# A change to a kernel

A Trainium2 kernel in raw Bass. Each change is traced through the code before it is run; then its result is given, and at the end why.

## The inputs

From the reference program:

~~~python
D_MODEL = 1024
BATCH = 1
SEQ = 256
DEPTH = 1
HEAD_DIM = D_MODEL // 16
GLA_HEADS = 4
GLA_DK = HEAD_DIM // 2
GLA_DV = HEAD_DIM
GLA_GATE_RANK = 16
GLA_GATE_TAU = 16.0
GLA_CHUNK = 64
CONV_CH = 4 * HEAD_DIM
CONV_GROUPS = 4
CONV_WIDTH = 31
DIFF_HEADS = 4
DIFF_D = HEAD_DIM
Q_BLOCK = 128
D_MIX = GLA_HEADS * GLA_DV + CONV_CH + DIFF_HEADS * 2 * DIFF_D
IN_SPLITS = (GLA_HEADS * GLA_DK, GLA_HEADS * GLA_DK, GLA_HEADS * GLA_DV, GLA_GATE_RANK,
             GLA_HEADS * GLA_DV, 2 * CONV_CH, DIFF_HEADS * 2 * DIFF_D,
             DIFF_HEADS * 2 * DIFF_D, DIFF_HEADS * 2 * DIFF_D)
N_IN = sum(IN_SPLITS)
N_GROUPS = 4
EXPERTS_PER_GROUP = 4
N_EXPERTS = N_GROUPS * EXPERTS_PER_GROUP
TOP_K = 2
D_EXPERT = D_MODEL // 4
EPS = 1e-6
DEPTH_2 = 2
HEAD_DIM_2 = D_MODEL // 16
NSA_HEADS = 8
NSA_KV_GROUPS = 2
FOX_HEADS = 4
MOBA_HEADS = 4
MIX_WIDTH = (NSA_HEADS + FOX_HEADS + MOBA_HEADS) * HEAD_DIM_2
ROPE_DIM = HEAD_DIM_2 // 4
ROPE_THETA = 500000.0
CMP_LEN = 32
def setup_inputs(seed=0):
    out = dict(first_inputs(seed))
    for name, value in second_inputs(seed + 1).items():
        if name != "x":
            out[name + "_2"] = value
    return out
def setup_inputs(seed=0):
    import zlib
    import numpy as np
    out = dict(_drawn_inputs(seed))
    spreads = {}
    factors = {'gla_norm_g': 5.258,
     'conv_norm_g': 5.446,
     'conv_norm_b': 8.0,
     'diff_qnorm_g': 2.752,
     'diff_knorm_g': 2.942,
     'diff_lq2': 8.0,
     'diff_subln_g': 2.906,
     'router_group_b': 6.696,
     'router_expert_b': 7.85,
     'norm_g_2': 3.64,
     'b_ada_2': 6.119,
     'fox_fbias_2': 64.0,
     'cmp_pos_2': 7.072}
    for name, (base, spread) in spreads.items():
        noise = np.random.default_rng([zlib.crc32(name.encode()), seed]).standard_normal(out[name].shape)
        drawn = base * np.exp(spread * noise) if base else spread * noise
        out[name] = __import__('jax').numpy.asarray(drawn.astype(out[name].dtype))
    for name, factor in factors.items():
        out[name] = (out[name] * factor).astype(out[name].dtype)
    return out
~~~

## The kernel

This version passes the check below. Parts that the changes do not touch are left out, as marked.

~~~python
from contextlib import ExitStack
import numpy as np
import concourse.bass as bass
from concourse import mybir
ALU = mybir.AluOpType
ACT = mybir.ActivationFunctionType
F32 = mybir.dt.float32
F32R = mybir.dt.float32r
I32 = mybir.dt.int32
X = mybir.AxisListType.X
D = 1024
EPS = 1e-6
UW = 2048
# ... lines 14 to 20 left out
ROWS = [("glang", 64), ("cng", 256), ("cnb", 256), ("qn", 64), ("kn", 64), ("lq1", 64), ("lk1", 64),
# ... lines 22 to 28 left out
COFF, NCOL = offsets(COLS)
ROFF, NROW = offsets(ROWS)
# ... lines 31 to 33 left out
class Queues:
# ... lines 35 to 37 left out
        self.last = {}
# ... lines 39 to 55 left out
        if chain and eng in self.last:
            add(self.last[eng])
        self.q[eng].append((fn, flat, tok))
        self.last[eng] = tok
        return tok
    def dma(self, eng, fn, sem, waits=()):
        flat = []
        def add(w):
            if w is None:
                return
            if isinstance(w, Tok):
                w.used = True
                flat.append(w)
            else:
                for v in w:
                    add(v)
        add(waits)
        n = self.dma_count.get(id(sem), 0) + 16
        self.dma_count[id(sem)] = n
        tok = Tok("dma", sem, n)
        self.q[eng].append((lambda e: fn(e).then_inc(sem, 16), flat, None))
        return tok
# ... lines 78 to 98 left out
class Build:
    def __init__(self, nc, io, order, dry, stage, dbg):
        self.nc, self.io, self.order, self.dry = nc, io, order, dry
# ... lines 102 to 111 left out
    def tt(self, out, a, b, op, w=(), chain=True):
        return self.dve(lambda e: e.tensor_tensor(out, a, b, op), w, chain)
    def ptt(self, out, a, b, op, w=()):
        return self.pool(lambda e: e.tensor_tensor(out, a, b, op), w, False)
    def ts(self, out, a, s1, op0, s2=None, op1=None, w=(), chain=True):
        if op1 is None:
            return self.dve(lambda e: e.tensor_scalar(out, a, s1, None, op0), w, chain)
        return self.dve(lambda e: e.tensor_scalar(out, a, s1, s2, op0, op1), w, chain)
    def cp(self, out, a, w=(), chain=True):
        return self.dve(lambda e: e.tensor_copy(out, a), w, chain)
    def acopy(self, out, a, w=(), chain=True, scale=1.0):
        return self.act(lambda e: e.activation(out, a, ACT.Copy, scale=scale), w, chain)
    def af(self, out, a, f, w=(), chain=True, **kw):
        return self.act(lambda e: e.activation(out, a, f, **kw), w, chain)
    def mm(self, out, lhsT, rhs, start, stop, w=()):
        return self.pe(lambda e: e.matmul(out, lhsT, rhs, start=start, stop=stop), w)
    def tr(self, out, in_, w=()):
        ident = self.ident[0:in_.shape[0], 0:in_.shape[0]]
        return self.pe(lambda e: e.transpose(out, in_, ident), [w, self.cw])
# ... lines 131 to 134 left out
    def load(self, n):
        key, width = self.order[n]
        slot = n % NRAW
        raw = self.raw[:, slot, 0:width]
        src = self.io["wu"][n, :, 0:width]
# ... lines 140 to 142 left out
    def split(self, n):
        key, width = self.order[n]
# ... lines 145 to 147 left out
        hi, lo = self.whi[:, m, 0:width], self.wlo[:, m, 0:width]
        th = self.acopy(hi, raw, [self.loaded[n], self.splfree[m]], chain=False)
# ... lines 150 to 153 left out
    def take(self, key, width=UW, split=True):
# ... lines 155 to 164 left out
    def ahead(self, n):
        total = n + 1 if self.dry else len(self.order)
        k = max(self.nload, n)
        while self.nload < min(n + NRAW, total):
            if self.nload - NRAW >= 0 and self.rawfree[self.nload % NRAW] is None:
# ... lines 170 to 172 left out
        while self.nahead < min(n + NSPL, total, self.nload):
            if self.order_split[self.nahead]:
                if self.nsplit >= NSPL and self.splfree[self.nsplit % NSPL] is None:
# ... lines 176 to 178 left out
            while self.nload < min(n + NRAW, total) and self.rawfree[self.nload % NRAW] is not None:
                self.load(self.nload)
                self.nload += 1
        assert self.nahead > n, (n, self.nahead, self.nload)
    def give(self, n, tok):
        if self.order_split[n]:
# ... lines 185 to 191 stand in the diff
        for i, kt in enumerate(kts):
            wh = self.whi[:, m, off + i * step:off + i * step + width]
            wl = self.wlo[:, m, off + i * step:off + i * step + width]
# ... lines 195 to 201 stand in the diff
    def up(self, name, j, hT, hw, first):
        n1 = self.take((name, "a", j))
        self.acc_a = n1
        outs = []
        m1, th1, tl1 = self.ready[n1]
        hi, lo = hT
        ab = []
        def tile(n, f, bank, w):
            m, th, tl = self.ready[n]
# ... lines 211 to 224 stand in the diff
        done = []
# ... lines 226 to 232 stand in the diff
    def hidden(self, f, ta, tb, hi, lo, free, gate=None, gw=None):
        r = self.hr % 4
        self.hr += 1
        s, p = self.sil[:, r, :], self.prd[:, r, :]
        t1 = self.af(s, self.ps[:, 4 + f, 0:256], ACT.Silu, [ta, self.silfree[r]], chain=False)
        self.bfree[4 + f] = t1
        late = self.modlate if f == 1 else None
        if gate is not None:
            t0 = self.tt(p, self.ps[:, 6 + f, 0:256], gate, ALU.mult, [tb, gw, self.silfree[r]], chain=False)
            self.bfree[6 + f] = [t0, late]
            t2 = self.tt(p, p, s, ALU.mult, [t1, t0], chain=False)
        else:
            t2 = self.tt(p, self.ps[:, 6 + f, 0:256], s, ALU.mult, [tb, t1, self.silfree[r]], chain=False)
            self.bfree[6 + f] = [t2, late]
        t3 = self.acopy(hi, p, [t2, free], chain=False)
        t4 = self.tt(lo, p, hi.bitcast(F32), ALU.subtract, [t3, free], chain=False)
        self.silfree[r] = [t3, t4]
        return [t3, t4]
    def rstd(self, out, ss, n, w):
        m = ss.shape[-1]
# ... lines 253 to 298 stand in the diff
        n = len(srcs)
        src = self.ps[0:srcs[0].shape[-1], b, 0:n * 128]
        if scale is not None:
            e = self.ts(dst, src, scale, ALU.mult, w=[tk, free], chain=False)
        elif eng == "act":
            e = self.acopy(dst, src, [tk, free], chain=False)
        else:
            e = self.cp(dst, src, [tk, free], chain=False)
        self.bfree[b] = e
        return e
    def attention(self, heads, vd, scale, w, emit, extra=None):
        G = 2
        n = len(heads)
        st = {}
        def scores(g):
            r = g % 2
            toks = []
            for i in range(G):
                qT, kT, V = heads[g * G + i]
                b = 2 * r + i
                bank = self.ps[:, b, :]
                m = [(bank[:, 0:128], qT[:, 0:128], kT[:, 0:128], 0, 0, 128),
                     (bank[:, 128:384], qT[:, 128:256], kT[:, 0:256], 1, 0, 256)]
                for (o, q_, k_, qt, k0, kn) in m:
                    first = self.mm(o, q_, k_, True, extra is None, [w, self.bfree[b]])
# ... lines 324 to 327 left out
            S = self.asb[:, r, :, :]
            ps2 = self.ps[:, 2 * r:2 * r + 2, 0:384]
            mask = self.mask[:, :].unsqueeze(1).to_broadcast([128, 2, 384])
            if scale is None:
                ta = self.tt(S, ps2, mask, ALU.add, [toks, self.asfree[r]])
            else:
                ta = self.tt(S, ps2, mask, ALU.add, [toks, self.asfree[r]])
# ... lines 335 to 341 left out
            for i in range(G):
                for t in range(2):
                    a, z = (0, 128) if t == 0 else (128, 384)
                    te.append(self.af(P[:, i, a:z], S[:, i, a:z], ACT.Exp, [t3, self.apfree[r], self.arfree[r]], chain=False,
                                      scale=scale, bias=self.anm[:, r, t, i:i + 1],
# ... lines 347 to 349 left out
            tr = self.dve(lambda e: e.reciprocal(self.ari[:, r, :, :], self.ars[:, r, :, :]), [te, self.aifree[r]], chain=False)
            self.arfree[r] = tr
            st[g] = (te, tr)
        def values(g):
            r = g % 2
            te, tr = st[g]
# ... lines 356 to 380 left out
            last = []
# ... lines 382 to 387 left out
            return last
# ... lines 389 to 398 left out
    def to_T(self, src, w):
        es, last = [], None
        for kp in range(4):
            b = kp
            for k in range(2):
                kt = 2 * kp + k
                for t in range(2):
                    o = self.ps[:, b, k * 256 + t * 128:k * 256 + t * 128 + 128]
                    last = self.tr(o, src[:, t, kt * 128:kt * 128 + 128], [w, self.bfree[b]])
            dst = self.xnT[:, 2 * kp:2 * kp + 2, :].rearrange("p a b -> p (a b)")
# ... lines 409 to 422 stand in the diff
            bt = [None, None]
            for half in range(2):
# ... lines 425 to 432 stand in the diff
                self.bfree[b] = evac(c, t, self.ps[:, b, 0:width], width, bt[t])
            if self.nada < self.adagoal:
                self.fill(2)
                self.flush(keep=1)
        return bt[1]
    def group_norm(self, y, ng, gs, sq, st, w):
        self.tt(sq, y, y, ALU.mult, w)
        t = self.dve(lambda e: e.tensor_reduce(st, sq, X, ALU.add), chain=True)
        r = self.rstd(st, st, gs, [t])
        return self.tt(y, y, st.unsqueeze(2).to_broadcast([128, ng, gs]), ALU.mult, [r])
    def negabs(self, out, a, w):
        return self.dve(lambda e: e.scalar_tensor_tensor(out, a, -1.0, a, ALU.mult, ALU.min), w, True)
    def log_sigmoid(self, z, a, w):
        self.negabs(a, z, w)
        t = self.Q.last["dve"]
        self.af(a, a, ACT.Exp, [t])
        t = self.af(a, a, ACT.Ln, bias=1.0)
        self.ts(z, z, 0.0, ALU.min)
        return self.tt(z, z, a, ALU.subtract, [t])
    def first_mixer(self):
# ... lines 453 to 458 stand in the diff
                e = self.acopy(pj[:, t, c:c + width], bank, [tk], chain=False)
            else:
                e = self.cp(pj[:, t, c:c + width], bank, [tk], chain=False)
            pw.append(e)
            return e
        last = self.proj_cb(("w_in", 0), 2832, (self.hhi, self.hlo), hs, evac)
        self.hfree = last
# ... lines 466 to 475 left out
        st = self.att(4, [128, 2, 3, 128])
        glr = self.att(8, [16, 256])
        tq = self.T4(qk[:, 0, :], [pj[:, 0, 0:128], pj[:, 1, 0:128]], [pw, last], scale=float(32 ** -0.5), b=4)
        tk_ = self.T4(qk[:, 1, :], [pj[:, 0, 128:256], pj[:, 1, 128:256]], [pw, last], b=5)
# ... lines 480 to 483 left out
        self.bfree[7] = t
# ... lines 485 to 495 left out
        t1 = self.tt(qe, ke, qk[:, 0, :].unsqueeze(1).to_broadcast([128, 8, 256]), ALU.mult, [t, tq])
        t2 = self.tt(ke, ke, qk[:, 1, :].unsqueeze(1).to_broadcast([128, 8, 256]), ALU.mult, [t, t1, tk_])
# ... lines 498 to 500 left out
        for h in range(4):
            P = slice(32 * h, 32 * h + 32)
            r = h % 2
            b01 = self.ps[:, 4 + r, 0:128]
            t = self.mm(b01, ke[P, 0, 0:128], qe[P, 0, 128:256], True, True, [t1, t2, self.bfree[4 + r]])
            e1 = self.acopy(st[:, r, 1, :], b01, [t, stf[r]], chain=False)
            self.bfree[4 + r] = e1
            ev = [e1]
            for blk in range(2):
                B = slice(128 * blk, 128 * blk + 128)
                for l in range(8):
                    bank = 2 * blk + l // 4
                    oo = self.ps[:, bank, (l % 4) * 128:(l % 4) * 128 + 128]
                    if l < 7:
                        a_, b_ = ke[P, l + 1, B], qe[P, l + 1, B]
                    else:
# ... lines 517 to 523 stand in the diff
                ev.append(self.dve(lambda e, dst=dst, ms=ms: e.tensor_reduce(dst, ms, X, ALU.add), [stf[r]], True))
            v = [pj[:, t_, 256 + 64 * h:320 + 64 * h] for t_ in range(2)]
            self.mm(ob[:, h, :], st[:, r, 0, :], v[0], True, True, [ev, self.bfree[6]])
            self.mm(ob[:, 4 + h, :], st[:, r, 1, :], v[0], True, False)
            stf[r] = t = self.mm(ob[:, 4 + h, :], st[:, r, 2, :], v[1], False, True)
# ... lines 529 to 531 left out
        self.bfree[6] = t
        self.group_norm(o, 8, 64, osq, self.st[:, 16:24], [t])
        t = self.tt(o, o, self.row("glang").unsqueeze(1).to_broadcast([128, 8, 64]), ALU.mult, [cw])
        tz = self.af(osq, pj[:, :, 528:784], ACT.Silu, [t])
        for t_ in range(2):
# ... lines 537 to 540 left out
        dg = sc(9, [128, 4, 128])
# ... lines 542 to 566 left out
        for t_ in range(2):
# ... lines 568 to 570 left out
        bk = self.ps[:, 2, :].rearrange("p (a b) -> p a b", b=64)
        mu = self.st[:, 24:32]
        t = self.cp(y, bk, [t])
        self.bfree[2] = t
# ... lines 575 to 598 left out
        for t_ in range(2):
# ... lines 600 to 610 left out
        for h in range(4):
            for m in range(2):
                heads.append((QK[64 * m:64 * m + 64, h, 0, :], QK[64 * m:64 * m + 64, h, 1, :],
                              lambda t_, h=h: pj[:, t_, 2320 + 128 * h:2448 + 128 * h]))
        def emit(i, t_, o_, ri, w):
            return self.ts(DO[:, t_, i, :], o_, ri, ALU.mult, w=w, chain=False)
# ... lines 617 to 622 left out
        for t_ in range(2):
            t = self.dve(lambda e, t_=t_: e.scalar_tensor_tensor(od[:, 4 * t_:4 * t_ + 4, :], D5[:, t_, :, 1, :],
                         lam[:, 3:4], D5[:, t_, :, 0, :], ALU.mult, ALU.add), [ow, lamt], True)
        self.group_norm(od, 8, 128, odq, self.st[:, 16:24], [t])
        self.ts(od, od, 0.8, ALU.mult)
        for t_ in range(2):
            m3 = self.tt(self.mix[:, t_, 512:1024].rearrange("p (h d) -> p h d", d=128), od[:, 4 * t_:4 * t_ + 4, :],
                         self.row("subg").unsqueeze(1).to_broadcast([128, 4, 128]), ALU.mult)
        self.debug("mix1", self.mix[:, :, :], [m3, m2, mg])
        self.pjfree = [ow, m3]
        self.hfree = [m3, ow]
# ... lines 634 to 642 stand in the diff
        mx, eq, idx = big
        self.dve(lambda e: e.tensor_reduce(mx, v, X, ALU.max), w, True)
        self.tt(eq, v, mx.unsqueeze(2).to_broadcast([128, 2, 4]), ALU.is_equal)
        self.tt(eq, eq, self.iom4[:, 0:8].rearrange("p (a b) -> p a b", a=2), ALU.mult)
        self.dve(lambda e: e.tensor_reduce(idx, eq, X, ALU.min), [], True)
        self.tt(oh, self.iom4[:, 0:8].rearrange("p (a b) -> p a b", a=2), idx.unsqueeze(2).to_broadcast([128, 2, 4]),
                ALU.is_equal)
        return mx
    def moe(self):
        cw = self.cw
        hs = self.norm_T(self.col("ffng"), None, cw)
        for t in range(2):
            for kt in range(8):
                tk = self.mm(self.ps[:, 7, t * 32:t * 32 + 20], self.hT[:, kt, t * 128:t * 128 + 128],
                             self.rw[:, kt, :], kt == 0, kt == 7, [hs, cw, self.bfree[7]])
        f = self.frt
        lg = f(0, [128, 2, 20])
        t = self.tt(lg, self.ps[:, 7, 0:64].rearrange("p (t c) -> p t c", t=2)[:, :, 0:20],
                    self.row("rb").unsqueeze(1).to_broadcast([128, 2, 20]), ALU.add, [tk, cw, self.pjfree])
        self.bfree[7] = t
# ... lines 663 to 671 left out
        es, tmp = f(70, [128, 2, 4, 4]), f(102, [128, 2, 4])
        el = lg[:, :, 4:20].rearrange("p t (g e) -> p t g e", g=4)
        for t_ in range(2):
            self.tt(es[:, t_], el[:, t_], goh[:, t_].unsqueeze(2).to_broadcast([128, 4, 4]), ALU.mult)
        for t_ in range(2):
# ... lines 677 to 682 left out
        self.ts(e8, oh1, -2.0, ALU.mult)
# ... lines 684 to 687 left out
        self.ts(den, m2, 1.0, ALU.add)
        self.dve(lambda e: e.reciprocal(den, den), [], True)
        self.tt(den, den, pg, ALU.mult)
        self.tt(oh2, oh2, m2.unsqueeze(2).to_broadcast([128, 2, 4]), ALU.mult)
        self.tt(oh1, oh1, oh2, ALU.add)
        self.tt(oh1, oh1, den.unsqueeze(2).to_broadcast([128, 2, 4]), ALU.mult)
        for t_ in range(2):
            t = self.tt(es[:, t_], goh[:, t_].unsqueeze(2).to_broadcast([128, 4, 4]),
                        oh1[:, t_].unsqueeze(1).to_broadcast([128, 4, 4]), ALU.mult)
        self.debug("gates", es, [t])
        gT = f(160, [16, 256])
        t = self.T4(gT, [es[:, 0].rearrange("p a b -> p (a b)"), es[:, 1].rearrange("p a b -> p (a b)")], [t], b=7)
        gb = self.gateb
        gw = []
        for p in range(8):
# ... lines 703 to 709 stand in the diff
            else:
                e = self.cp(dst, self.ps[:, b, :], [tk, self.pjfree], chain=False)
            self.bfree[b] = e
# ... lines 713 to 718 stand in the diff
            for t_ in range(2):
                for c in range(2):
                    b = 2 * t_ + c
                    for k in range(2):
                        hi = self.mhid[:, e_ % 2, 0, k, t_ * 128:t_ * 128 + 128]
                        lo = self.mhid[:, e_ % 2, 1, k, t_ * 128:t_ * 128 + 128]
                        wh = self.whi[:, m, k * 1024 + c * 512:k * 1024 + c * 512 + 512]
                        wl = self.wlo[:, m, k * 1024 + c * 512:k * 1024 + c * 512 + 512]
                        s = e_ == 0 and k == 0
                        w = [hid, th, tl, self.bfree[b] if s else None]
# ... lines 729 to 734 stand in the diff
        prev = None
        for e_ in range(16):
            ta, tb = self.up(("moe", e_), 0, (self.hhi, self.hlo), hs, False)
            hid = []
            for f_ in range(2):
                hid += self.hidden(f_, ta[f_], tb[f_], self.mhid[:, e_ % 2, 0, f_, :], self.mhid[:, e_ % 2, 1, f_, :],
                                   [hf[e_ % 2], self.pjfree], gate=gb[:, e_, :], gw=gw)
            self.fill()
            if prev is not None:
                down(e_ - 1, prev)
                self.fill()
            prev = hid
# ... lines 747 to 760 stand in the diff
        for _ in range(k):
            if self.nada >= self.adagoal:
                return
            n = self.nada
            self.nada += 1
            l, j, half = n // 72, n // 2 % 36, n % 2
            slot, r = n % NADA, (n // 2) % NACC
            dst, src = self.adaw[:, slot, :], self.io["wada"][n]
            ld = self.Q.dma("sp", lambda e, dst=dst, src=src: e.dma_start(dst, src), self.s_ada[slot], self.adafree[slot])
            w = self.adaw[:, slot, :].rearrange("p (k c) -> p k c", k=4)
            acc = self.acc[:, r, :]
            c = self.ca[:, 4 * half:4 * half + 4].unsqueeze(2).to_broadcast([128, 4, 256])
            first = [ld, self.cact]
            t = self.ptt(w, w, c, ALU.mult, first)
            t = self.ptt(w[:, 0:2, :], w[:, 0:2, :], w[:, 2:4, :], ALU.add, [t])
            if half:
# ... lines 777 to 784 left out
        tk = None
# ... lines 786 to 803 left out
    def flush(self, bank=7, keep=0):
# ... lines 805 to 807 left out
    def ada(self, l):
# ... lines 809 to 818 left out
        self.modw = self.dve(lambda e: e.scalar_tensor_tensor(m4[:, :, 1, :], m4[:, :, 1, :], 1.0, ng, ALU.add, ALU.mult),
                             [self.modt[l], self.cw], True)
    def gate_rows(self, i):
        m4 = self.mod.rearrange("p (i s k) -> p i s k", i=3, s=3)
        f = 0.5 if i != 1 else 1.0
        gw = []
        for c in range(2):
            for k in range(4):
                dgt = self.dgt[:, k, :]
                col = m4[:, i, 2, 4 * c + k:4 * c + k + 1]
                d = self.ts(dgt, self.ident, col, ALU.mult, f, ALU.mult, w=[self.modw, self.dgtf[k]], chain=False)
                self.dgtf[k] = tk = self.mm(self.ps[:, 4 + c, 128 * k:128 * k + 128], self.ones[:, 0:128], dgt, True, True,
                                            [d, self.bfree[4 + c]])
            e = self.acopy(self.gbc[:, 512 * c:512 * c + 512], self.ps[:, 4 + c, :], [tk, self.gbcfree], chain=False)
            self.bfree[4 + c] = e
            gw.append(e)
        self.gw = gw
    def gated_add(self, i, t_, c, bank, tk):
        tmp = self.xn[:, t_, c:c + 512]
        a = self.tt(tmp, bank, self.gbc[:, c:c + 512], ALU.mult, [tk, self.gw, self.xnfree], chain=False)
# ... lines 839 to 845 stand in the diff
        hs = self.norm_T(mod[:, 2 * i, 1, :], mod[:, 2 * i, 0, :], self.modw)
        hid = []
        for j in range(11):
            ta, tb = self.up(("ffn", l, i), j, (self.hhi, self.hlo), hs, False)
            for f_ in range(2):
                ft = 2 * j + f_
                hid.append(self.hidden(f_, ta[f_], tb[f_], self.hidhi[:, ft, :], self.hidlo[:, ft, :], self.hidfree))
            self.fill()
# ... lines 854 to 859 stand in the diff
            for t_ in range(2):
                for c in range(2):
                    b = 2 * t_ + c
                    for k in range(2):
                        ft = 2 * j + k
                        hi = self.hidhi[:, ft, t_ * 128:t_ * 128 + 128]
                        lo = self.hidlo[:, ft, t_ * 128:t_ * 128 + 128]
                        wh = self.whi[:, m, k * 1024 + c * 512:k * 1024 + c * 512 + 512]
                        wl = self.wlo[:, m, k * 1024 + c * 512:k * 1024 + c * 512 + 512]
                        s = j == 0 and k == 0
# ... lines 870 to 884 stand in the diff
        f = self.rsc
        pos, ang, k, r = f(0, [128, 2]), f(2, [128, 2, 8]), f(18, [128, 2, 8]), f(34, [128, 2, 8])
        self.cp(pos, self.posi, [self.cw])
        for t_ in range(2):
            self.ts(ang[:, t_, :], self.row("inv"), pos[:, t_:t_ + 1], ALU.mult)
# ... lines 890 to 894 left out
        for out, quarter, add in ((self.sinT, 0.0, 0.0), (self.cosT, 0.25, float(np.pi / 2))):
            self.ts(k, ang, float(1 / two_pi), ALU.mult, quarter, ALU.add)
            self.ts(k, k, magic, ALU.add)
            self.ts(k, k, magic, ALU.subtract)
# ... lines 899 to 901 left out
            self.ts(r, r, add, ALU.add)
            t = self.ts(r, r, 3.1415925, ALU.min, -3.1415925, ALU.max)
            t = self.af(out, r, ACT.Sin, [t])
# ... lines 905 to 916 left out
        self.tt(b, r2, s, ALU.mult, chain=False)
        self.tt(d, r1, s, ALU.mult, chain=False)
        self.tt(e, r2, c, ALU.mult, chain=False)
        t = self.tt(r1, a, b, ALU.subtract)
        return self.tt(r2, e, d, ALU.add)
    def mixer(self, l):
        pj = self.pj2
        cw = self.cw
        mod = self.mod.rearrange("p (i s k) -> p i s k", i=3, s=3)
        hs = self.norm_T(mod[:, 1, 1, :], mod[:, 1, 0, :], self.modw)
# ... lines 927 to 934 left out
        last = self.proj_cb(("w_in2", l), 2844, (self.hhi, self.hlo), hs, evac)
        self.hfree = last
        for lo, nh in ((0, 10), (768, 2), (1024, 2), (2076, 8)):
            rw = self.rope(lo, nh, pw)
# ... lines 939 to 941 left out
        KS = sc(4, [128, 2, 256])
        ZZ = sc(6, [128, 4, 256])
        A = sc(10, [128, 2, 16, 30])
# ... lines 945 to 951 left out
        for t_ in range(2):
            src = pj[:, t_, 0:512].rearrange("p (g h d) -> p h g d", g=2, d=64)
            wq.append(self.cp(QR[:, t_], src, [w0, self.mixfree], chain=False))
            src = pj[:, t_, 512:768].rearrange("p (j d) -> p j d", d=64).unsqueeze(2).to_broadcast([128, 4, 2, 64])
# ... lines 956 to 965 left out
        tks = self.T4(KS[:, 0:2, :].rearrange("p a b -> p (a b)"),
                      [pj[:, 0, 768:896], pj[:, 1, 768:896], pj[:, 0, 1024:1152], pj[:, 1, 1024:1152]], w0, b=2, eng="act")
        tz = []
        for kv in range(2):
# ... lines 970 to 974 left out
            src = self.ps[:, 4 + kv, :].rearrange("p (g t) -> p g t", g=2)
# ... lines 976 to 979 left out
        ta = []
# ... lines 981 to 987 left out
        th = self.acopy(Ah, A, [ta, self.afree])
# ... lines 989 to 994 left out
        for kv in range(2):
            b = 4 + kv
            for half in range(2):
                n = self.take(("cw1", l, kv, half))
                m, wh_, wl_ = self.ready[n]
                for k in range(8):
                    kt = 8 * half + k
                    wh, wl = self.whi[:, m, 256 * k:256 * k + 256], self.wlo[:, m, 256 * k:256 * k + 256]
# ... lines 1003 to 1018 left out
        self.bfree[4] = ek
# ... lines 1020 to 1024 left out
        self.bfree[5] = ev
# ... lines 1026 to 1029 left out
        for t_ in range(2):
# ... lines 1031 to 1037 left out
        for t_ in range(2):
# ... lines 1039 to 1042 left out
        self.bfree[6] = self.bfree[7] = t
# ... lines 1044 to 1062 left out
        for t_ in range(2):
# ... lines 1064 to 1097 left out
        src = self.ps[0:1, 4:6, :].rearrange("p a (b c) -> p (a b) c", c=256)
        e1 = self.ts(F8, src, 8.0, ALU.mult, w=[tk])
        e2 = self.ts(nF, src, -8.0, ALU.mult, w=[tk])
        self.bfree[4] = self.bfree[5] = e2
# ... lines 1102 to 1111 left out
        def extra(i, o_, qt, kn):
            self.mm(o_, F8[0:1, i, 128 * qt:128 * qt + 128], self.ones[0:1, 0:kn], False, False, [e1, e2])
            return self.mm(o_, self.ones[0:1, 0:128], nF[0:1, i, 0:kn], False, True)
        for base, Q_, vcol, ex in ((512, QF, 1816, extra), (768, QM, 2588, None)):
            heads = []
            for h in range(4):
                P = slice(64 * (h % 2), 64 * (h % 2) + 64)
                heads.append((Q_[P, 2 * (h // 2), :], Q_[P, 2 * (h // 2) + 1, :],
                              lambda t_, h=h, vcol=vcol: pj[:, t_, vcol + 64 * h:vcol + 64 * h + 64]))
            def emit2(i, t_, o_, ri, w, base=base):
                return self.ts(self.mix[:, t_, base + 64 * i:base + 64 * i + 64], o_, ri, ALU.mult, w=[w, self.mixfree], chain=False)
            ow = [ow, self.attention(heads, 64, 0.125, [tf], emit2, extra=ex)]
        self.debug("mix2", self.mix[:, :, :], [ow])
        self.hfree = [ow]
        hs, tl = self.to_T(self.mix, ow)
        self.mixfree = tl
        self.hidfree = [ow, tl]
        def evac2(c, t, bank, width, tk):
# ... lines 1130 to 1136 stand in the diff
    def afr(self):
        return [self.asfree, self.apfree, self.aptfree, self.pjfree]
# ... lines 1139 to 1145 stand in the diff
        dl = self.Q.dma("sp", lambda e: e.dma_start(fg, self.io["fing"].to_broadcast([128, D])), self.s_fg, [self.hfree])
        out = self.io["out"].rearrange("b (t p) d -> p (b t) d", p=128)
        for t in range(2):
            o = self.xn[:, t, :]
            e = self.dve(lambda e, t=t, o=o: e.scalar_tensor_tensor(o, self.x[:, t, :], self.st[:, 2 + t:3 + t], fg,
                                                                    ALU.mult, ALU.mult), [r, dl], True)
            self.Q.dma("sp", lambda e, t=t, o=o: e.dma_start(out[:, t, :], o), self.s_out, [e])
    def col(self, name):
        a, n = COFF[name]
        return self.colp[:, a:a + n]
    def row(self, name):
        a, n = ROFF[name]
        return self.rowp[:, a:a + n]
    def build(self):
        nc, io = self.nc, self.io
        with ExitStack() as ctx:
            def sb(name, shape, dt=F32):
                return ctx.enter_context(nc.sbuf_tensor(name, shape, dt))
            self.ps = ctx.enter_context(nc.psum_tensor("ps", [128, 8, 512], F32))[:, :, :]
# ... lines 1165 to 1202 left out
            self.colp = sb("colp", [128, NCOL])[:, :]
            self.rowp = sb("rowp", [128, NROW])[:, :]
            cst = sb("cst", [128, NCST])
# ... lines 1206 to 1212 left out
            gf = greg[:, :]
            self.gmask = gf[:, 0:1024].rearrange("p (a b) -> p a b", b=128)
            self.sel16 = gf[0:16, 1024:3072].rearrange("p (a b) -> p a b", b=128)
            self.rw = sb("rw", [128, 8, 20])[:, :, :]
# ... lines 1217 to 1221 left out
            self.st = sb("st", [128, 72])[:, :]
# ... lines 1223 to 1246 left out
            self.ahi = areg[:, 0:960].rearrange("p (a b c) -> p a b c", a=2, b=16)
            self.alo = areg[:, 960:1920].rearrange("p (a b c) -> p a b c", a=2, b=16)
            sems = {e: ctx.enter_context(nc.semaphore("s_" + e)) for e in ("pe", "dve", "act", "pool", "sp")}
# ... lines 1250 to 1255 stand in the diff
            self.nunit = self.nload = self.nahead = self.nsplit = 0
            self.upn = self.hr = 0
            self.loaded, self.ready = [], {}
# ... lines 1259 to 1262 left out
            self.xnfree = self.hfree = self.pjfree = self.mixfree = None
            self.hidfree = self.modfree = self.gbcfree = self.afree = None
            self.dgtf = [None] * 4
# ... lines 1266 to 1276 stand in the diff
            self.cact = self.af(self.ca, self.col("c"), ACT.Silu, [self.cw])
            self.run_stages()
            self.left = nc.sbuf_usable_end - nc.sbuf_base
            self.Q.number()
            block = ctx.enter_context(nc.Block())
            Q = self.Q
            n_out = Q.dma_count.get(id(self.s_out), 0)
            @block.sync
            def _(e):
                Q.run("sp", e)
                e.wait_ge(self.s_out, n_out)
            @block.scalar
            def _(e):
                Q.run("act", e)
            @block.vector
            def _(e):
                Q.run("dve", e)
            @block.gpsimd
            def _(e):
                Q.run("pool", e)
# ... lines 1297 to 1318 left out
CSOFF, NCST = offsets(CONSTS)
# ... lines 1320 to 1348 left out
def unit(inp, key):
    name = key[0]
    kind = name[0] if isinstance(name, tuple) else name
    if kind in ("w_in", "w_out", "w_in2", "w_out2"):
        w = inp[{"w_in": "w_in", "w_out": "w_out", "w_in2": "w_in_2", "w_out2": "w_out_2"}[kind]][name[1]]
        c, half = key[1], key[2]
# ... lines 1355 to 1366 left out
    if kind == "cw1":
        _, l, kv, half = key
# ... lines 1369 to 1372 left out
    for n, (key, width) in enumerate(order):
# ... lines 1374 to 1380 left out
def small_inputs(inp):
    f = np.float32
    colp = np.zeros((128, NCOL), f)
# ... lines 1384 to 1396 left out
    rowp = np.zeros((1, NROW), f)
# ... lines 1398 to 1413 left out
    rw = np.concatenate([inp["router_group_w"][0], inp["router_expert_w"][0]], 1)
    rw = np.ascontiguousarray(rw.reshape(8, 128, 20).transpose(1, 0, 2))
# ... lines 1416 to 1423 left out
SHAPES = {"x": (1, 256, D), "colp": (128, NCOL), "rowp": (1, NROW), "rw": (128, 8, 20), "cw2": (128, 768),
          "cst": (128, NCST), "cst2": (128, 3072), "fing": (1, D)}
def program(nc, order, split, stage=9, dbg=None):
    io = {k: nc.dram_tensor("in_" + k, s, F32, kind="ExternalInput").ap() for k, s in SHAPES.items()}
    io["pos"] = nc.dram_tensor("in_pos", (128, 2), I32, kind="ExternalInput").ap()
    io["wu"] = nc.dram_tensor("in_wu", (len(order) if order else 400, 128, UW), F32, kind="ExternalInput").ap()
    io["wada"] = nc.dram_tensor("in_wada", (144, 128, 1024), F32, kind="ExternalInput").ap()
# ... lines 1431 to 1450 left out
~~~

## The check

Each version is built for the chip and then run in the instruction-level simulator with its race detector on. The run must end, and the outputs must be finite and agree with the reference within bounds. A version can fail by a data race, a semaphore race, a deadlock, NaN or inf, wrong values, a read of memory that it has not written, or a refusal by the build. The simulator fills memory that was never written with NaN and refuses most reads of bytes that still belong to an earlier tile.

## Change 1, to the kernel above

~~~diff
--- before.py
+++ after.py
@@ -185,7 +185,7 @@
             self.splfree[self.ready[n][0]] = tok
         else:
             self.rawfree[n % NRAW] = tok
-    def lin_rows(self, bank, hT, kts, n, kt0, off, width, step, t, first, last, w=()):
+    def lin_rows(self, bank, hT, hw, kts, n, off, width, step, t, first, last, w=()):
         m, th, tl = self.ready[n]
         hi, lo = hT
         tok = None
@@ -195,7 +195,7 @@
             xh, xl = hi[:, kt, t * 128:t * 128 + 128], lo[:, kt, t * 128:t * 128 + 128]
             f = first and i == 0
             la = last and i == len(kts) - 1
-            self.mm(bank, xh, wh, f, False, [w, th] if i == 0 else ())
+            self.mm(bank, xh, wh, f, False, [w, hw[kt // 2], th] if i == 0 else hw[kt // 2])
             self.mm(bank, xl, wh, False, False)
             tok = self.mm(bank, xh, wl, False, la, [tl] if i == 0 else ())
         return tok
@@ -211,14 +211,13 @@
             for kt in range(8):
                 c = kt * 256 + f * 128
                 wh, wl = self.whi[:, m, c:c + 128], self.wlo[:, m, c:c + 128]
-                self.mm(bank, wh, hi[:, kt, :], kt == 0, False, [w, th] if kt == 0 else ())
+                self.mm(bank, wh, hi[:, kt, :], kt == 0, False, [w, hw[kt // 2], th] if kt == 0 else hw[kt // 2])
                 self.mm(bank, wh, lo[:, kt, :], False, False)
                 tok = self.mm(bank, wl, hi[:, kt, :], False, kt == 7, [tl] if kt == 0 else ())
             return tok
         ta = [None, None]
-        bk = [4 + (2 * self.upn + f) % 4 for f in range(2)] if False else [4, 5]
         for f in range(2):
-            ta[f] = tile(n1, f, self.ps[:, bk[f], 0:256], [hw, self.bfree[bk[f]]])
+            ta[f] = tile(n1, f, self.ps[:, 4 + f, 0:256], [self.bfree[4 + f]])
         self.give(n1, ta[1])
         n2 = self.take((name, "b", j))
         tb = [None, None]
@@ -226,7 +225,7 @@
         for f in range(2):
             if f == 1 and len(self.accs) > 1:
                 done, tk = self.sum_acc(7, 1)
-            tb[f] = tile(n2, f, self.ps[:, 6 + f, 0:256], [hw, self.bfree[6 + f]])
+            tb[f] = tile(n2, f, self.ps[:, 6 + f, 0:256], [self.bfree[6 + f]])
         self.give(n2, tb[1])
         self.modlate = self.put_mod(7, done, tb[1])
         return ta, tb
@@ -253,46 +252,50 @@
         t = self.ts(out, ss, 1.0 / n, ALU.mult, EPS, ALU.add, w)
         return self.pool(lambda e: e.tensor_tensor(out, out, self.mhalf[:, 0:m], ALU.pow), [t, self.cw])
     def norm_T(self, g, shift, gw):
-        toks = []
-        tn = []
+        dg, sq = [], []
         for t in range(2):
-            tk = self.af(self.xn[:, t, :], self.x[:, t, :], ACT.Square, [self.xw, self.xnfree],
+            tk = self.af(self.xn[:, t, :], self.x[:, t, :], ACT.Square, [self.xw[t], self.xnfree], chain=False,
                          accum_out=self.st[:, t:t + 1])
-            tn.append(tk)
-        r = self.rstd(self.st[:, 2:4], self.st[:, 0:2], D, tn)
-        for t in range(2):
-            toks.append(self.ts(self.xn[:, t, :], self.x[:, t, :], self.st[:, 2 + t:3 + t], ALU.mult, w=[r]))
-        last = None
-        es = []
+            sq.append(tk)
+            r = self.rstd(self.st[:, 2 + t:3 + t], self.st[:, t:t + 1], D, [tk])
+            d = self.ts(self.dgt[:, t, :], self.ident, self.st[:, 2 + t:3 + t], ALU.mult, w=[r, self.dgtf[t]])
+            dg.append(d)
+        self.xnfree = sq
+        tk = [None] * 4
         for kp in range(4):
-            b = kp
+            for t in range(2):
+                for k in range(2):
+                    kt = 2 * kp + k
+                    o = self.ps[:, kp, k * 256 + t * 128:k * 256 + t * 128 + 128]
+                    tk[kp] = self.mm(o, self.x[:, t, kt * 128:kt * 128 + 128], self.dgt[:, t, :], True, True,
+                                     [dg[t], self.bfree[kp]])
+        self.dgtf[0] = self.dgtf[1] = tk[3]
+        hs = []
+        for kp in range(4):
+            es = []
             for k in range(2):
                 kt = 2 * kp + k
-                for t in range(2):
-                    o = self.ps[:, b, k * 256 + t * 128:k * 256 + t * 128 + 128]
-                    tk = self.tr(o, self.xn[:, t, kt * 128:kt * 128 + 128], [toks[t], self.bfree[b]])
-            for k in range(2):
-                kt = 2 * kp + k
-                src = self.ps[:, b, k * 256:k * 256 + 256]
-                if shift is None:
-                    e = self.ts(self.hT[:, kt, :], src, g[:, kt:kt + 1], ALU.mult, w=[tk, gw, self.mixfree], chain=False)
+                src = self.ps[:, kp, k * 256:k * 256 + 256]
+                w = [tk[kp], gw, self.mixfree]
+                if k:
+                    bias = 0.0 if shift is None else shift[:, kt:kt + 1]
+                    e = self.af(self.hT[:, kt, :], src, ACT.Identity, w, chain=False, scale=g[:, kt:kt + 1], bias=bias)
+                elif shift is None:
+                    e = self.ts(self.hT[:, kt, :], src, g[:, kt:kt + 1], ALU.mult, w=w, chain=False)
                 else:
                     e = self.ts(self.hT[:, kt, :], src, g[:, kt:kt + 1], ALU.mult, shift[:, kt:kt + 1], ALU.add,
-                                w=[tk, gw, self.mixfree], chain=False)
+                                w=w, chain=False)
                 es.append(e)
-            self.bfree[b] = e
-            last = tk
-        self.xnfree = last
-        hs = []
-        for q in range(2):
-            h = self.acopy(self.hhi[:, 4 * q:4 * q + 4, :], self.hT[:, 4 * q:4 * q + 4, :], [es[4 * q + 3], self.hfree],
-                           chain=False)
-            l = self.tt(self.hlo[:, 4 * q:4 * q + 4, :], self.hT[:, 4 * q:4 * q + 4, :],
-                        self.hhi[:, 4 * q:4 * q + 4, :].bitcast(F32), ALU.subtract, [h], chain=False)
-            hs += [h, l]
+            self.bfree[kp] = es
+            hs.append(self.halves(kp, self.hT, es))
         self.mixfree = hs
         self.silfree = [hs] * 4
         return hs
+    def halves(self, kp, src, w):
+        c = slice(2 * kp, 2 * kp + 2)
+        h = self.acopy(self.hhi[:, c, :], src[:, c, :], [w, self.hfree], chain=False)
+        l = self.tt(self.hlo[:, c, :], src[:, c, :], self.hhi[:, c, :].bitcast(F32), ALU.subtract, [h, w], chain=False)
+        return [h, l]
     def T4(self, dst, srcs, w, free=None, b=7, scale=None, eng="dve"):
         for i, s in enumerate(srcs):
             tk = self.tr(self.ps[0:s.shape[-1], b, i * 128:i * 128 + 128], s, [w, self.bfree[b]])
@@ -409,14 +412,7 @@
             e = self.cp(dst, self.ps[:, b, :], [last, self.hfree], chain=False)
             self.bfree[b] = e
             es.append(e)
-        hs = []
-        for q in range(2):
-            h = self.acopy(self.hhi[:, 4 * q:4 * q + 4, :], self.xnT[:, 4 * q:4 * q + 4, :],
-                           [es[2 * q + 1], self.hfree], chain=False)
-            l = self.tt(self.hlo[:, 4 * q:4 * q + 4, :], self.xnT[:, 4 * q:4 * q + 4, :],
-                        self.hhi[:, 4 * q:4 * q + 4, :].bitcast(F32), ALU.subtract, [h, self.hfree], chain=False)
-            hs += [h, l]
-        return hs, last
+        return [self.halves(kp, self.xnT, [es[kp]]) for kp in range(4)], last
     def proj_cb(self, name, ncols, hT, hw, evac):
         for c in range(0, ncols, 512):
             width = min(512, ncols - c)
@@ -425,8 +421,8 @@
                 n = self.take((name, c, half), 4 * width)
                 for t in range(2):
                     b = (2 * (c // 512) + t) % 4
-                    bt[t] = self.lin_rows(self.ps[:, b, 0:width], hT, range(4 * half, 4 * half + 4), n, 0, 0, width,
-                                          width, t, half == 0, half == 1, [hw, self.bfree[b]] if half == 0 else [hw])
+                    bt[t] = self.lin_rows(self.ps[:, b, 0:width], hT, hw, range(4 * half, 4 * half + 4), n, 0, width,
+                                          width, t, half == 0, half == 1, self.bfree[b] if half == 0 else None)
                 self.give(n, bt[1])
             for t in range(2):
                 b = (2 * (c // 512) + t) % 4
@@ -453,6 +449,7 @@
         pj = self.pj1
         cw = self.cw
         hs = self.norm_T(self.col("mixg"), None, cw)
+        self.gmw = self.Q.dma("act", lambda e: e.dma_start(self.gf, self.io["cst2"]), self.s_c[4], hs)
         pw = []
         def evac(c, t, bank, width, tk):
             if t == 0:
@@ -517,7 +514,7 @@
                         a_, b_ = qk[P, 1, B], qk[P, 0, B]
                     t = self.mm(oo, a_, b_, True, True, [self.bfree[bank], t1, t2])
                 e2 = self.tt(mk, self.ps[:, 2 * blk:2 * blk + 2, :].rearrange("p a (b c) -> p (a b) c", c=128),
-                             self.gmask, ALU.mult, [t, cw])
+                             self.gmask, ALU.mult, [t, self.gmw])
                 self.bfree[2 * blk] = self.bfree[2 * blk + 1] = e2
                 ms = mk.rearrange("p l i -> p i l")
                 dst = st[:, r, 2 * blk, :]
@@ -634,9 +631,9 @@
         hs, tl = self.to_T(self.mix, [m3, m2, mg])
         def evac2(c, t, bank, width, tk):
             e = self.tt(self.x[:, t, c:c + width], bank, self.x[:, t, c:c + width], ALU.add, [tk])
-            self.xw.append(e)
+            self.xw[t].append(e)
             return e
-        self.xw = []
+        self.xw = [[], []]
         self.hfree = self.proj_cb(("w_out", 0), 1024, (self.hhi, self.hlo), hs, evac2)
         self.debug("x1", self.x[:, :, :], self.xw)
     def first_max(self, oh, v, big, n, w):
@@ -703,7 +700,7 @@
             b = 4 + p % 4
             for k in range(2):
                 tk = self.mm(self.ps[:, b, 256 * k:256 * k + 256], self.sel16[:, 2 * p + k, :], gT, True, True,
-                             [t, cw, self.bfree[b]])
+                             [t, self.gmw, self.bfree[b]])
             dst = gb[:, 2 * p:2 * p + 2, :].rearrange("p a b -> p (a b)")
             if p % 2:
                 e = self.acopy(dst, self.ps[:, b, :], [tk, self.pjfree], chain=False)
@@ -713,6 +710,7 @@
             gw.append(e)
         self.cw2 = self.Q.dma("act", lambda e: e.dma_start(self.w2, self.io["cw2"]), self.s_c[6], [tk])
         hf = [None, None]
+        tks = [None] * 4
         def down(e_, hid):
             n = self.take(("down", e_))
             m, th, tl = self.ready[n]
@@ -729,6 +727,7 @@
                         self.mm(self.ps[:, b, :], hi, wh, s, False, w)
                         self.mm(self.ps[:, b, :], lo, wh, False, False)
                         tk = self.mm(self.ps[:, b, :], hi, wl, False, e_ == 15 and k == 1)
+                    tks[b] = tk
             self.give(n, tk)
             hf[e_ % 2] = tk
             return tk
@@ -747,14 +746,14 @@
         self.hfree = tb[1]
         tk = down(15, prev)
         self.flush()
-        self.xw = []
+        self.xw = [[], []]
         for t_ in range(2):
             for c in range(2):
                 b = 2 * t_ + c
                 e = self.tt(self.x[:, t_, c * 512:c * 512 + 512], self.ps[:, b, :], self.x[:, t_, c * 512:c * 512 + 512],
-                            ALU.add, [tk])
+                            ALU.add, [tks[b]])
                 self.bfree[b] = e
-                self.xw.append(e)
+                self.xw[t_].append(e)
         self.hidfree = [tk, self.xw]
         self.debug("x2", self.x[:, :, :], self.xw)
     def fill(self, k=1):
@@ -839,7 +838,7 @@
         self.gbcfree = a
         xs = self.x[:, t_, c:c + 512]
         b = self.tt(xs, xs, tmp, ALU.add, [a], chain=False)
-        self.xw.append(b)
+        self.xw[t_].append(b)
         return a
     def ffn(self, l, i):
         mod = self.mod.rearrange("p (i s k) -> p i s k", i=3, s=3)
@@ -854,6 +853,7 @@
         self.hfree = tb[1]
         self.flush()
         self.gate_rows(2 * i)
+        tks = [None] * 4
         for j in range(11):
             n = self.take(("w2", l, i, j))
             m, th, tl = self.ready[n]
@@ -870,15 +870,16 @@
                         self.mm(self.ps[:, b, :], hi, wh, s, False, [hid[ft], th, tl, self.bfree[b] if s else None])
                         self.mm(self.ps[:, b, :], lo, wh, False, False)
                         tk = self.mm(self.ps[:, b, :], hi, wl, False, j == 10 and k == 1)
+                    tks[b] = tk
             self.give(n, tk)
             if j < 10:
                 self.fill(1)
                 self.flush(keep=1)
         self.hidfree = [tk]
-        self.xw = []
+        self.xw = [[], []]
         for t_ in range(2):
             for c in range(2):
-                self.bfree[2 * t_ + c] = self.gated_add(2 * i, t_, 512 * c, self.ps[:, 2 * t_ + c, :], tk)
+                self.bfree[2 * t_ + c] = self.gated_add(2 * i, t_, 512 * c, self.ps[:, 2 * t_ + c, :], tks[2 * t_ + c])
         self.xnfree = None
         self.debug("xf%d%d" % (l, i), self.x[:, :, :], self.xw)
     def rope_tables(self):
@@ -1130,7 +1131,7 @@
             return self.gated_add(1, t, c, bank, tk)
         self.dgtf = [ow] * 4
         self.gate_rows(1)
-        self.xw = []
+        self.xw = [[], []]
         self.hfree = self.proj_cb(("w_out2", l), 1024, (self.hhi, self.hlo), hs, evac2)
         self.xnfree = None
         self.debug("xm%d" % l, self.x[:, :, :], self.xw)
@@ -1139,7 +1140,7 @@
     def final(self):
         tn = []
         for t in range(2):
-            tn.append(self.af(self.xn[:, t, :], self.x[:, t, :], ACT.Square, [self.xw, self.xnfree],
+            tn.append(self.af(self.xn[:, t, :], self.x[:, t, :], ACT.Square, [self.xw[t], self.xnfree],
                               accum_out=self.st[:, t:t + 1]))
         r = self.rstd(self.st[:, 2:4], self.st[:, 0:2], D, tn)
         fg = self.fing
@@ -1250,6 +1251,7 @@
             self.s_raw = [ctx.enter_context(nc.semaphore(f"s_raw{i}")) for i in range(NRAW)]
             self.s_c = [ctx.enter_context(nc.semaphore(f"s_c{i}")) for i in range(8)]
             self.s_ada = [ctx.enter_context(nc.semaphore(f"s_ada{i}")) for i in range(NADA)]
+            self.s_x = [ctx.enter_context(nc.semaphore(f"s_x{i}")) for i in range(2)]
             self.s_out = ctx.enter_context(nc.semaphore("s_out"))
             self.s_fg = ctx.enter_context(nc.semaphore("s_fg"))
             self.Q = Queues(nc, sems)
@@ -1266,11 +1268,13 @@
             self.asfree, self.apfree, self.aptfree = [None] * 2, [None] * 2, [None] * 2
             self.anfree, self.arfree, self.aifree = [None] * 2, [None] * 2, [None] * 2
             ld = lambda i, dst, src: self.Q.dma("act", lambda e: e.dma_start(dst, src), self.s_c[i])
-            xt = [ld(0, self.x, io["x"].rearrange("b (t p) d -> p (b t) d", p=128))]
-            self.xw = xt
-            self.cw = [ld(1, self.colp, io["colp"]), ld(2, self.rowp, io["rowp"].to_broadcast([128, NROW])),
-                       ld(3, cst[:, :], io["cst"]), ld(4, gf, io["cst2"]), ld(5, self.rw, io["rw"]),
+            xs = io["x"].rearrange("b (t p) d -> p (b t) d", p=128)
+            self.xw = [[self.Q.dma("sp", lambda e: e.dma_start(self.x[:, 0, :], xs[:, 0, :]), self.s_x[0])],
+                       [self.Q.dma("sp", lambda e: e.dma_start(self.x[:, 1, :], xs[:, 1, :]), self.s_x[1])]]
+            self.cw = [ld(3, cst[:, :], io["cst"]), ld(1, self.colp, io["colp"]),
+                       ld(2, self.rowp, io["rowp"].to_broadcast([128, NROW])), ld(5, self.rw, io["rw"]),
                        ld(7, self.posi, io["pos"])]
+            self.gf = gf
             self.nada, self.adafree, self.adalast = 0, [None] * NADA, None
             self.adagoal = 72
             self.accs, self.accfree, self.modt, self.modlate = [], [None] * NACC, [None] * 2, None
~~~

### Trace

1. Hunks in order.
 - `lin_rows`: signature gains `hw`, loses `kt0`; waits become per-pair `hw[kt // 2]`.
 - `up`/`tile`: same indexing; banks stay 4+f and 6+f.
 - `norm_T`: squares and rstd per token tile, `dgt[:, 0:2, :]` as diagonals, PE matmul of `x` by the diagonal into banks 0 to 3, evacuation split between DVE (k=0) and ACT (k=1).
 - `halves`: new helper over hhi/hlo pairs; `to_T` returns four pairs.
 - `proj_cb`: passes `hw`; bank wait only for half 0.
 - `first_mixer`: `cst2` load moved here on s_c[4], waits `hs`; gmask readers wait `gmw`.
 - `xw`: two lists.
 - moe: sel16 matmuls wait `gmw`; `tks` per bank.
 - ffn, `gated_add`, `mixer`, `final`: `tks`, `xw[t_]`.
 - build: two `s_x` semaphores, x loaded in halves on sp, `cw` without cst2, `self.gf`.

2. `lin_rows` indices. In `proj_cb`, half 0 gives kts 0..3, so hw[0], hw[0], hw[1], hw[1]; half 1 gives 4..7, so hw[2], hw[2], hw[3], hw[3]. `norm_T` and `to_T` both return four entries, each `[h, l]`. The xl matmul follows the xh matmul of the same kt on PE, after both waits. `None` and nested lists pass through the printed flattening form `if w is None: return` / `for v in w: add(v)`. For half 1 the bank needs no new wait, since accumulation continues there. This closes.

3. `up`: tile f=0, kt=0 waits bfree[4], hw[0], th; kt=7 waits hw[3]. The second call, `tb`, waits the same. `bk` was [4, 5], so `4 + f` is the same bank. Both callers (`moe`, `ffn`) hand over `norm_T`'s list. Closed.

4. `norm_T` arithmetic. `mm(o, x[:, t, kt*128:...], dgt[:, t, :])` computes lhsT.T @ rhs: o[m, j] = sum over p of x[p, m] * diag[p, j] = x[j, m] * r[j]. That is the old transpose of the scaled rows. Output columns k*256 + t*128 tile the 512 columns: 0, 256 for t=0, then 128, 384 for t=1. Every matmul is start and stop. The Trainium skill says `first_mm` clears bits, not data, and nothing accumulates afterwards, so earlier columns survive. One matmul writes 128 columns in one bank. Closed.

5. Statistics. Square t writes xn[t] and st[:, t], waiting xw[t] and xnfree. Then DVE `ts` writes st[:, 2+t] waiting on that square, Pool pow waits `t` and `cw`, and DVE `d` waits r. `ident` comes from cst, in `cw`, and r waited for `cw`. Square 1 (st column 1) and rstd 0 (column 2) touch different bytes. PE reads x[t] after dg[t], which is after the square, which is after xw[t]. Closed.

6. Is `dgt` free when written? `dgtf[t]` is None first, then tk[3], the last PE reader. `gate_rows` waits dgtf[k] and leaves its own matmul tokens; `norm_T` waits those. Slots 2 and 3 are untouched by `norm_T`. `mixer` sets `self.dgtf = [ow] * 4`, hinting that the buffer shares memory with attention scratch. Before moe's `norm_T`, the diagonal depends on xw, on w_out's matmuls, on `to_T`, on m3, and on attention. In the opposite direction, scratch writes after `norm_T` follow projection results, later than tk[3] on PE. The placement of `dgt` is left out; if it shares the gmask columns, gmask is only read inside the first mixer and by DVE before. No printed overlap destroys live data, though this is not fully visible.

7. `x` as PE operand: the next writer is the residual add, which waits on a later PE token. MATMULs start and complete in order by the Trainium skill's TensorE page, so no write overtakes the transposing reads.

8. Evacuation. For kp, `ts` on DVE reads bank kp columns 0:256 and `af` Identity on ACT reads 256:512; both wait tk[kp] and are chain=False. Can both be inside one bank at once? Yes, nothing orders them. The Trainium skill's PSUM page says ScalarE-read with VectorE-read on one bank × quadrant raises PSUM_COLLISION on hardware. The two accesses are reads of disjoint bytes, and their outputs are different hT slices, so as memory accesses there is no read-write or write-write pair. Whether the check's detector counts two reads as a bank conflict is not settled by the printed lines. This remains an open risk for B.

9. The rest of the evacuation. Identity takes `scale=g[:, kt:kt+1]` and bias as 0.0 or `shift[:, kt:kt+1]`, both [128,1] pointer forms that ACTIVATE accepts; in and out are F32. `bfree[kp] = es` holds both readers, so the next PE write to bank kp waits both engines. mixfree guards hT for both engines, since `w` carries it. Mod columns now have an ACT reader; later DVE work in `hidden` waits matmuls that waited hw, so a later rewrite behind `gate_rows` is ordered after it. Closed.

10. `halves`: h waits w and hfree; l waits h and w, thus hfree by way of h. With kp=3 the slice is 6:8. In `to_T`, es[kp] covers xnT 2kp:2kp+2, exactly the slice. Closed.

11. xn. `xnfree = sq` because PE no longer reads xn. `gated_add` writes xn[t] after sq; the next Square of xn[t] waits xw[t], which holds both adds for that t, the readers of that tmp. Closed.

12. `gmw`: ACT queue DMA waits `hs`. All h's are earlier on ACT and each l needs only its h, so ACT's wait is met; no cycle. s_c[4] has one increment of 16 and one value. First gmask read: `[t, self.gmw]`; first sel16 read: `[t, self.gmw, ...]`. `self.gf` is set before `run_stages`. `cw2` still waits the last sel16 matmul. Any greg use that shared the bytes before is ordered by `hs` only as far as the printed lines go.

13. x load: xs[:, 0, :] and xs[:, 1, :] on s_x[0] and s_x[1], one DMA per semaphore, each ending at 16. The first Square waits xw[t]. The lambdas read `xs`, which no printed later line in `build` rebinds. cw lists s_c 3, 1, 2, 5, 7, one load each. Closed.

14. `tks`: `tks[b] = tk` sits after the k loop, for b = 0..3. On the last trip (e_=15 or j=10) k=1 closes each bank, so tks[b] is the stop matmul of bank b. Adds for bank 0 may run while PE writes banks 1 to 3: different banks. Does weaker ordering expose other memory? hT and hhi writes wait the norm matmuls, which follow all of down on PE. xn[0] and dgt[0] start earlier, but no printed line shows the down matmuls reading either. Closed.

15. Weighing. Waits, indices and values hold everywhere printed. The riskiest new access is the shared-bank evacuation of step 8: its data hazards are closed by `w = [tk[kp], gw, self.mixfree]` and `self.bfree[kp] = es`, while the read-read bank conflict would be the first failure if the detector counts it. Second is the hidden placement of `dgt`. The forecast is a pass, with B as the main alternative.

Verdict before the run: it passes the check (chance of passing: 75 in 100).

### Result

The version failed with a data race.

~~~text
PsumBankConflict: PSUM bank conflict (core 0): DVE READ(ps) and the earlier Activation READ(ps) both use PSUM bank 0, partitions 0-31, and nothing orders them: the earlier instruction is Activation instruction #9 and engine DVE is only synchronized with Activation instructions through #8.
Prior Instruction I-1067 : ACT Activation wait:S[s_pe]>=1 out=[dt.float32@mix_set+256:[[2048, 128], [1, 256]]] in=[dt.float32@ps_set+256:[[4096, 128], [1, 256]], 0, dt.float32@colp_set+1:[[473, 128], [1, 1]], 0] func=ActivationFunctionType.Identity  update:S[s_act]++1
Current Instruction I-2846 : DVE TensorScalarPtr wait:S[s_c7]>=16 out=[dt.float32@mix_set:[[2048, 128], [1, 256]]] in=[dt.float32@ps_set:[[4096, 128], [1, 256]], dt.float32@colp_set:[[473, 128], [1, 1]]] op0=AluOpType.mult reverse0=False op1=AluOpType.bypass reverse1=False apply_transpose=False is_tensor_scalar_addr=False is_scalar_tensor_tensor=False is_tensor_tensor_scan=False negate_second_output=False  update:S[s_dve]++1
~~~

## Trying a fix

Step 8 found it. For kp=0 the prior ACT Identity (k=1, ps+256, `mix_set+256`) and the current DVE `ts` (k=0) read bank 0. Both wait `tk[kp]`; DVE knows ACT only through #8, not #9. Choosing the engine by kp gives each bank one reader engine.

~~~diff
--- before.py
+++ after.py
@@ -278,5 +278,5 @@
                 src = self.ps[:, kp, k * 256:k * 256 + 256]
                 w = [tk[kp], gw, self.mixfree]
-                if k:
+                if kp % 2:
                     bias = 0.0 if shift is None else shift[:, kt:kt + 1]
                     e = self.af(self.hT[:, kt, :], src, ACT.Identity, w, chain=False, scale=g[:, kt:kt + 1], bias=bias)
~~~

DVE now reads banks 0 and 2, ACT banks 1 and 3, so no bank has two concurrent readers; both engines still share the evacuation. `self.bfree[kp] = es` and `halves` wait for both reads of a bank, and the arithmetic is unchanged. No wait, buffer or cycle is added. The remaining risk is a second fault hidden by this first one: the placement of `dgt`, or of the late `cst2` load, in memory whose declarations are left out. Chance of passing: 80 in 100.

The patched version passed the check.

The run confirms that one reading engine per bank removes the conflict, and no hidden fault showed in the simulator; the patched version was not run on a chip. The patch cures the fault and adds no wait. It gives up only the overlap of both engines inside one bank: each engine still evacuates two of the four banks. The pass does not show where `dgt` lies, and the printed lines show no second place to mend.

## Why change 1 failed

The deciding rule is in the Trainium skill's PSUM page: two engines on one bank × quadrant collide, reads against reads included, at disjoint columns too. Before the change both k evacuations were DVE `ts`, so one engine read each bank. A chip would be harmed whenever the reads overlap in time: that page reports status 1004 and mostly wrong data for colliding readers.

The trace in hindsight. Step 8 found the exact place and gave the page's rule. Its remark that "there is no read-write or write-write pair" is true but does not decide the case, since the rule covers two reads. It went wrong in leaving the bank conflict as a risk that "is not settled by the printed lines". The check fails a version for a data race, and the cited page includes reads against reads. With `chain=False` on both and no token between them, that was enough to forecast a failure.

Step 15 then let the memory-hazard closure ("its data hazards are closed by...") outweigh it. The token `tk[kp]` and `self.bfree[kp] = es` order the readers against PE, not against each other. Two slips decide nothing: step 9 counts the bias 0.0 as a [128,1] pointer form, though it is a constant, and step 3 says that the second call "waits the same", though it waits for the banks 6 and 7 through `self.bfree[6 + f]`.

The other doubt, the placement of `dgt` in step 6, rests on left-out lines that are the same in the patched version, which met no failure from it in the simulator.

To carry over. When a change lets ScalarE and VectorE both access one PSUM bank in the same 32-partition quadrant, look for something that orders the two accesses against each other; disjoint columns and read-only access do not make it safe.
